# A change to a kernel

A Trainium2 kernel in Tile. Each change is traced through the code before it is run; then its result is given, and at the end why.

## The reference

~~~python
import numpy as np
def setup_inputs():
    batch, seq_len, vocab = 8, 1024, 8192
    logits = np.random.randn(batch, seq_len, vocab).astype(np.float32)
    labels = np.random.randint(0, vocab, (batch, seq_len)).astype(np.int32)
    return {
        "logits": logits,
        "labels": labels,
    }
def reference(logits: np.ndarray, labels: np.ndarray) -> np.ndarray:
    logits_max = np.max(logits, axis=-1, keepdims=True)
    exp_logits = np.exp(logits - logits_max)
    softmax = exp_logits / np.sum(exp_logits, axis=-1, keepdims=True)
    batch, seq_len, vocab = logits.shape
    one_hot = np.zeros_like(logits)
    batch_idx = np.arange(batch)[:, None]
    seq_idx = np.arange(seq_len)[None, :]
    one_hot[batch_idx, seq_idx, labels] = 1.0
    return (softmax - one_hot).astype(np.float32)
import numpy as _np_drawn
_drawn = setup_inputs
def setup_inputs():
    _np_drawn.random.seed(115843249)
    return _drawn()
~~~

## The kernel

This version passes the check below.

~~~python
from contextlib import ExitStack
import concourse.bass as bass
import concourse.tile as tile
from concourse import mybir
from concourse._compat import with_exitstack
P = 128
G = 2
SLOTS = 3
LOADS = "sssrrwwwwwwwwwwwwwwwwwwwwwwwwrrr"
STORES = "rrwrwrwrwrwrwrwrwrwrwrwrwrrrrrrr"
ORDER = "rrbbbbbbbbbbbbbbbbbbbbbbbrrrrrrr"
@with_exitstack
def kernel_body(
    ctx: ExitStack,
    tc: tile.TileContext,
    logits: bass.AP,
    labels: bass.AP,
    out: bass.AP,
):
    nc = tc.nc
    fp32 = mybir.dt.float32
    i32 = mybir.dt.int32
    i16 = mybir.dt.int16
    u8 = mybir.dt.uint8
    bf16 = mybir.dt.bfloat16
    Act = mybir.ActivationFunctionType
    Alu = mybir.AluOpType
    x_nv = logits.flatten_outer_dims()
    o_nv = out.flatten_outer_dims()
    N, V = x_nv.shape
    T = N // P
    B = T // G
    W = V // 4
    lab_bp = labels.rearrange("a b -> (a b)").rearrange("(b q) -> b q", q=G * P)
    x_b = x_nv.rearrange("(b p j) v -> b p j v", p=P, j=G)
    o_b = o_nv.rearrange("(b p j) v -> b p j v", p=P, j=G)
    const = ctx.enter_context(tc.tile_pool(name="const", bufs=1))
    psum = ctx.enter_context(tc.tile_pool(name="psum", bufs=1, space=bass.MemoryType.PSUM))
    X = const.tile([P, SLOTS, G, V], fp32)
    lab_raw = const.tile([B, G * P], labels.dtype)
    lab_f = const.tile([B, G, P], fp32)
    ident = const.tile([B, B], fp32)
    lab = const.tile([P, G, B], i32)
    part = const.tile([P, G, B], i32)
    word = const.tile([P, G, B], fp32)
    unit = const.tile([P, G, B], fp32)
    minus = const.tile([P, G, B], fp32)
    count16 = const.tile([P, W], i16)
    away = const.tile([P, W], bf16)
    m, s, r = (const.tile([P, T], fp32, name=n) for n in ("m", "s", "r"))
    hot = psum.tile([P, G, W], i32)
    lab_ps = hot[:, 0, :].bitcast(fp32)[:, :T].rearrange("p (j b) -> p j b", j=G)
    with tc.tile_critical():
        sem = tc.alloc_semaphore
        got = [[sem(f"got{i}{q}") for q in range(4)] for i in range(SLOTS)]
        put = [[sem(f"put{i}{q}") for q in range(4)] for i in range(SLOTS)]
        lab_got, dve, act, pe, pool = (sem(n) for n in ("lab_got", "dve", "act", "pe", "pool"))
        count = {}
        def run(engine, waits, counter, method, **operands):
            waits = list(dict.fromkeys(waits))
            for w in waits[:-1]:
                engine.wait_ge(*w)
            instruction = getattr(engine, method)(**operands)
            for w in waits[-1:]:
                instruction._wait_ge(*w)
            step = 16 if method == "dma_start" else 1
            instruction.then_inc(counter, step)
            count[counter.name] = count.get(counter.name, 0) + step
            return counter, count[counter.name]
        every, rows = slice(0, P), slice(0, G)
        one = [slice(j, j + 1) for j in range(G)]
        halves = [slice(i, P, 2) for i in range(2)]
        quarters = [slice(i, P, 4) for i in range(4)]
        PIECES = {
            "r": [(every, js) for js in one],
            "s": [(ps, js) for js in one for ps in halves],
            "w": [(every, rows)],
            "h": [(ps, rows) for ps in halves],
            "q": [(ps, rows) for ps in quarters],
        }
        def meets(a, b):
            sets = [[set(range(*d.indices(n))) for d, n in zip(p, (P, G))] for p in (a, b)]
            return all(x & y for x, y in zip(*sets))
        loaded, stored = {}, {}
        maxed, summed, marked, finished, freed = {}, {}, {}, {}, {}
        def load(b):
            loaded[b] = []
            before = stored.get(b - SLOTS, [])
            for q, piece in enumerate(PIECES[LOADS[b]]):
                ps, js = piece
                free = [w for other, w in before if meets(piece, other)]
                queue = nc.scalar if LOADS[b] == "s" and ps == halves[1] else nc.sync
                w = run(
                    queue, free, got[b % SLOTS][q], "dma_start",
                    out=X[ps, b % SLOTS, js, :], in_=x_b[b, ps, js, :],
                )
                loaded[b].append((piece, w))
        def store(t):
            b, j = divmod(t, G)
            stored.setdefault(b, [])
            for q, piece in enumerate(PIECES[STORES[b]]):
                ps, js = piece
                if js.stop != j + 1:
                    continue
                w = run(
                    nc.scalar, [finished[t]], put[b % SLOTS][q], "dma_start",
                    out=o_b[b, ps, js, :], in_=X[ps, b % SLOTS, js, :],
                )
                stored[b].append((piece, w))
        def row(t):
            return X[:, t // G % SLOTS, t % G, :]
        def at(tile_, t):
            return tile_[:, t % G, t // G : t // G + 1]
        def row_max(t):
            b, j = divmod(t, G)
            arrived = {w[0].name: w for piece, w in loaded[b] if meets(piece, (every, one[j]))}
            maxed[t] = run(
                nc.vector, arrived.values(), dve, "tensor_reduce",
                out=m[:, t : t + 1], in_=row(t), axis=mybir.AxisListType.X, op=Alu.max, negate=True,
            )
        def exponentials(t):
            w = run(
                nc.scalar, [maxed[t]], act, "activation",
                out=row(t), in_=row(t), func=Act.Exp, bias=m[:, t : t + 1], scale=1.0,
                accum_out=s[:, t : t + 1],
            )
            summed[t] = w
        def mark(t):
            if t >= T:
                return
            w = run(
                nc.scalar, ([made] if t < G else [freed[t - G]]) + ([marked[t - 1]] if t else []), act, "activation",
                out=away[:], in_=count16[:], func=Act.Abs, bias=at(word, t), scale=1.0,
            )
            marked[t] = run(
                nc.scalar, [w], act, "activation",
                out=hot[:, t % G, :], in_=away[:], func=Act.Relu, bias=at(unit, t), scale=at(minus, t),
            )
        def finish(t, n=1):
            w = run(nc.vector, [summed[t]], dve, "reciprocal", out=r[:, t : t + 1], in_=s[:, t : t + 1])
            bytes_ = hot[:, t % G, :].bitcast(u8)
            for i in range(n):
                c = slice(i * V // n, (i + 1) * V // n)
                last = run(
                    nc.vector, [marked[t], w] if i == 0 else [], dve, "scalar_tensor_tensor",
                    out=row(t)[:, c], in0=row(t)[:, c], scalar=r[:, t : t + 1], in1=bytes_[:, c],
                    op0=Alu.mult, op1=Alu.subtract,
                )
            finished[t] = freed[t] = last
        w_raw = run(nc.scalar, [], lab_got, "dma_start", out=lab_raw[:], in_=lab_bp)
        for b in range(SLOTS):
            load(b)
        w = run(nc.gpsimd, [], pool, "memset", ap=ident[:], constant=0.0)
        w_ident = run(
            nc.gpsimd, [w], pool, "affine_select",
            out=ident[:], in_=ident[:], compare_op=Alu.not_equal, fill=1.0,
            base=0, pattern=[[-1, B]], channel_multiplier=1,
        )
        w_made = run(
            nc.gpsimd, [], pool, "iota", out=count16[:], pattern=[[1, W]], base=0, channel_multiplier=0
        )
        step = mybir.dt.size(labels.dtype) // 4
        lab32 = lab_raw[:].bitcast(i32).rearrange("b (p j s) -> b j p s", j=G, s=step)
        w_lab = run(nc.vector, [w_raw], dve, "tensor_copy", out=lab_f[:], in_=lab32[:, :, :, 0])
        for j in range(G):
            w = run(
                nc.tensor, [w_ident, w_lab], pe, "transpose",
                out=lab_ps[:, j, :], in_=lab_f[:, j, :], identity=ident[:],
            )
        w = run(nc.vector, [w], dve, "tensor_copy", out=lab[:], in_=lab_ps)
        w = run(
            nc.vector, [w], dve, "tensor_scalar",
            out=part[:], in0=lab[:], scalar1=2, scalar2=None, op0=Alu.arith_shift_right,
        )
        w_word = run(
            nc.vector, [w], dve, "tensor_scalar",
            out=word[:], in0=part[:], scalar1=-1.0, scalar2=None, op0=Alu.mult,
        )
        w = run(
            nc.vector, [w_word], dve, "tensor_scalar",
            out=lab[:], in0=lab[:], scalar1=3, scalar2=None, op0=Alu.bitwise_and,
        )
        w = run(
            nc.vector, [w], dve, "tensor_copy", out=minus[:], in_=lab[:]
        )
        powers = [256.0**k for k in range(4)]
        w = run(
            nc.vector, [w], dve, "tensor_scalar",
            out=unit[:], in0=minus[:], scalar1=0.0, scalar2=powers[0], op0=Alu.is_equal, op1=Alu.mult,
        )
        for k in (1, 2, 3):
            w = run(
                nc.vector, [w], dve, "tensor_scalar",
                out=part[:].bitcast(fp32), in0=minus[:], scalar1=float(k),
                scalar2=powers[k], op0=Alu.is_equal, op1=Alu.mult,
            )
            w = run(
                nc.vector, [w], dve, "tensor_tensor",
                out=unit[:], in0=unit[:], in1=part[:].bitcast(fp32), op=Alu.add,
            )
        made_dve = run(
            nc.vector, [w], dve, "tensor_scalar",
            out=minus[:], in0=unit[:], scalar1=-1.0, scalar2=None, op0=Alu.mult,
        )
        nc.scalar.wait_ge(*w_made)
        made = made_dve
        row_max(0)
        exponentials(0)
        mark(0)
        mark(1)
        for b in range(B):
            t0, t1 = b * G, b * G + 1
            nxt = t1 + 1
            if ORDER[b] == "b":
                if t0 not in maxed:
                    row_max(t0)
                    exponentials(t0)
                row_max(t1)
                exponentials(t1)
                finish(t0)
                store(t0)
                mark(t0 + G)
                finish(t1)
                store(t1)
                mark(t1 + G)
                if b + SLOTS < B:
                    load(b + SLOTS)
                continue
            if t0 not in maxed:
                row_max(t0)
                exponentials(t0)
            row_max(t1)
            finish(t0)
            exponentials(t1)
            store(t0)
            mark(t0 + G)
            ahead = nxt < T and ORDER[b + 1] == "r"
            if ahead:
                row_max(nxt)
            finish(t1, 1 if t1 + 1 < T else 2)
            if ahead:
                exponentials(nxt)
            store(t1)
            mark(t1 + G)
            if b + SLOTS < B:
                load(b + SLOTS)
        for b in range(B - SLOTS, B):
            for _, w in stored[b]:
                nc.scalar.wait_ge(*w)
_INS = ['logits', 'labels']
_OUTS = [((8, 1024, 8192), 'float32')]
def kernel(**inputs):
    import numpy as _np
    import concourse.bacc as _bacc
    import concourse.tile as _tile
    from concourse import mybir as _mybir
    from concourse.bass_utils import run_bass_kernel_spmd as _run
    nc = _bacc.Bacc("TRN2", target_bir_lowering=False, num_devices=1)
    arrays, args = {}, []
    for name in _INS:
        a = _np.ascontiguousarray(inputs[name])
        if a.dtype.kind in "iu":
            a = a.astype(_np.int64)
        arrays[f"in_{name}_dram"] = a
        args.append(nc.dram_tensor(f"in_{name}_dram", a.shape, _mybir.dt.from_np(a.dtype), kind="ExternalInput").ap())
    for i, (shape, dtype) in enumerate(_OUTS):
        dt = _mybir.dt.from_np(_np.dtype(dtype))
        args.append(nc.dram_tensor(f"out_{i}_dram", shape, dt, kind="ExternalOutput").ap())
    with _tile.TileContext(nc) as tc:
        kernel_body(tc, *args)
    r = _run(nc, [arrays], core_ids=[0])
    got = tuple(r.results[0][f"out_{i}_dram"] for i in range(len(_OUTS)))
    return got[0]
~~~

## The check

Each version is built for the chip and then run in the instruction-level simulator with its race detector on. The run must end, and the outputs must be finite and agree with the reference within bounds. A version can fail by a data race, a semaphore race, a deadlock, NaN or inf, wrong values, a read of memory that it has not written, or a refusal by the build. The simulator fills memory that was never written with NaN and refuses most reads of bytes that still belong to an earlier tile. Tile gives a tile its slot at its first write; tiles of one tag take their slots in the order in which the code first writes them, while other ready work may be reordered; a deadlock over slots is found when the kernel is built. The race detector takes semaphore waits and drains, with what follows from them, as order. Queue order serves between TensorE's matmuls and transposes, except in the row-tile case below; on another engine it does not order a compute instruction's write after an earlier compute instruction's read, whatever the distance. It also counts as data races, when nothing orders them, two engines on one PSUM bank and 32-partition quadrant, reads included; two matmuls from different row tiles of one tiling mode into one bank and quadrant; and two Pool instructions in which different Q7 cores both read or both write the same 16 partitions, the cores being counted from each operand's start partition. A wait on an engine's compute instruction covers its earlier compute instructions. Most reads of SBUF or PSUM bytes last written under another tensor's name are refused, padding included.

## Change 1, to the kernel above

~~~diff
--- before.py
+++ after.py
@@ -30,7 +30,9 @@
     N, V = x_nv.shape
     T = N // P
     B = T // G
-    W = V // 4
+    C = 1664
+    D = V - C
+    W = D // 4
     lab_bp = labels.rearrange("a b -> (a b)").rearrange("(b q) -> b q", q=G * P)
     x_b = x_nv.rearrange("(b p j) v -> b p j v", p=P, j=G)
     o_b = o_nv.rearrange("(b p j) v -> b p j v", p=P, j=G)
@@ -45,10 +47,12 @@
     word = const.tile([P, G, B], fp32)
     unit = const.tile([P, G, B], fp32)
     minus = const.tile([P, G, B], fp32)
-    count16 = const.tile([P, W], i16)
+    count16 = const.tile([P, max(C, W)], i16)
+    flag = const.tile([P, C], bf16)
+    tail = const.tile([P, G, B], fp32)
     away = const.tile([P, W], bf16)
     m, s, r = (const.tile([P, T], fp32, name=n) for n in ("m", "s", "r"))
-    hot = psum.tile([P, G, W], i32)
+    hot = psum.tile([P, G, V // 4], i32)
     lab_ps = hot[:, 0, :].bitcast(fp32)[:, :T].rearrange("p (j b) -> p j b", j=G)
     with tc.tile_critical():
         sem = tc.alloc_semaphore
@@ -82,7 +86,7 @@
             sets = [[set(range(*d.indices(n))) for d, n in zip(p, (P, G))] for p in (a, b)]
             return all(x & y for x, y in zip(*sets))
         loaded, stored = {}, {}
-        maxed, summed, marked, finished, freed = {}, {}, {}, {}, {}
+        maxed, summed, inverse, marked, finished, flagged, trimmed, freed = ({} for _ in range(8))
         def load(b):
             loaded[b] = []
             before = stored.get(b - SLOTS, [])
@@ -103,7 +107,7 @@
                 if js.stop != j + 1:
                     continue
                 w = run(
-                    nc.scalar, [finished[t]], put[b % SLOTS][q], "dma_start",
+                    nc.scalar, [finished[t], trimmed[t]], put[b % SLOTS][q], "dma_start",
                     out=o_b[b, ps, js, :], in_=X[ps, b % SLOTS, js, :],
                 )
                 stored[b].append((piece, w))
@@ -130,23 +134,41 @@
                 return
             w = run(
                 nc.scalar, ([made] if t < G else [freed[t - G]]) + ([marked[t - 1]] if t else []), act, "activation",
-                out=away[:], in_=count16[:], func=Act.Abs, bias=at(word, t), scale=1.0,
+                out=away[:], in_=count16[:, :W], func=Act.Abs, bias=at(word, t), scale=1.0,
             )
             marked[t] = run(
                 nc.scalar, [w], act, "activation",
-                out=hot[:, t % G, :], in_=away[:], func=Act.Relu, bias=at(unit, t), scale=at(minus, t),
+                out=hot[:, t % G, :W], in_=away[:], func=Act.Relu, bias=at(unit, t), scale=at(minus, t),
             )
         def finish(t, n=1):
             w = run(nc.vector, [summed[t]], dve, "reciprocal", out=r[:, t : t + 1], in_=s[:, t : t + 1])
+            inverse[t] = w
             bytes_ = hot[:, t % G, :].bitcast(u8)
             for i in range(n):
-                c = slice(i * V // n, (i + 1) * V // n)
+                c = slice(i * D // n, (i + 1) * D // n)
                 last = run(
                     nc.vector, [marked[t], w] if i == 0 else [], dve, "scalar_tensor_tensor",
                     out=row(t)[:, c], in0=row(t)[:, c], scalar=r[:, t : t + 1], in1=bytes_[:, c],
                     op0=Alu.mult, op1=Alu.subtract,
                 )
             finished[t] = freed[t] = last
+        def scale_tail(t):
+            w = run(
+                nc.scalar, [inverse[t]], act, "activation",
+                out=row(t)[:, D:], in_=row(t)[:, D:], func=Act.Copy, bias=0.0, scale=r[:, t : t + 1],
+            )
+            trimmed[t] = run(
+                nc.gpsimd, [w, flagged[t]], pool, "tensor_tensor",
+                out=row(t)[:, D:], in0=row(t)[:, D:], in1=flag[:], op=Alu.subtract,
+            )
+            flag_tail(t + 1)
+        def flag_tail(t):
+            if t >= T:
+                return
+            flagged[t] = run(
+                nc.gpsimd, [trimmed[t - 1]] if t else [w_made, made], pool, "tensor_scalar",
+                out=flag[:], in0=count16[:, :C], scalar1=at(tail, t), scalar2=None, op0=Alu.is_equal,
+            )
         w_raw = run(nc.scalar, [], lab_got, "dma_start", out=lab_raw[:], in_=lab_bp)
         for b in range(SLOTS):
             load(b)
@@ -157,7 +179,7 @@
             base=0, pattern=[[-1, B]], channel_multiplier=1,
         )
         w_made = run(
-            nc.gpsimd, [], pool, "iota", out=count16[:], pattern=[[1, W]], base=0, channel_multiplier=0
+            nc.gpsimd, [], pool, "iota", out=count16[:], pattern=[[1, max(C, W)]], base=0, channel_multiplier=0
         )
         step = mybir.dt.size(labels.dtype) // 4
         lab32 = lab_raw[:].bitcast(i32).rearrange("b (p j s) -> b j p s", j=G, s=step)
@@ -172,6 +194,10 @@
             nc.vector, [w], dve, "tensor_scalar",
             out=part[:], in0=lab[:], scalar1=2, scalar2=None, op0=Alu.arith_shift_right,
         )
+        w = run(
+            nc.vector, [w], dve, "tensor_scalar",
+            out=tail[:], in0=lab[:], scalar1=-float(D), scalar2=None, op0=Alu.add,
+        )
         w_word = run(
             nc.vector, [w], dve, "tensor_scalar",
             out=word[:], in0=part[:], scalar1=-1.0, scalar2=None, op0=Alu.mult,
@@ -206,6 +232,7 @@
         made = made_dve
         row_max(0)
         exponentials(0)
+        flag_tail(0)
         mark(0)
         mark(1)
         for b in range(B):
@@ -218,9 +245,11 @@
                 row_max(t1)
                 exponentials(t1)
                 finish(t0)
+                scale_tail(t0)
                 store(t0)
+                finish(t1)
+                scale_tail(t1)
                 mark(t0 + G)
-                finish(t1)
                 store(t1)
                 mark(t1 + G)
                 if b + SLOTS < B:
@@ -232,6 +261,7 @@
             row_max(t1)
             finish(t0)
             exponentials(t1)
+            scale_tail(t0)
             store(t0)
             mark(t0 + G)
             ahead = nxt < T and ORDER[b + 1] == "r"
@@ -240,6 +270,7 @@
             finish(t1, 1 if t1 + 1 < T else 2)
             if ahead:
                 exponentials(nxt)
+            scale_tail(t1)
             store(t1)
             mark(t1 + G)
             if b + SLOTS < B:
~~~

### Trace

1. The diff, hunk by hunk.
 - Shapes: `C = 1664`, `D = V - C` = 6528, `W = D // 4` = 1632 (it was 2048).
 - Tiles: `count16` becomes [128, 1664] i16; `flag` [128, 1664] bf16 and `tail` [128, 2, 32] fp32 are new; `away` shrinks to 1632; `hot` keeps 2048 words per row.
 - Dictionaries: `inverse`, `flagged` and `trimmed` are added.
 - `store`: also waits for `trimmed[t]` (semaphore `pool`).
 - `mark`: uses columns `:W` of `count16` and `hot`.
 - `finish`: records `inverse[t]` and covers columns 0 to 6527.
 - `scale_tail`, `flag_tail`: ScalarE scales columns 6528 to 8191, Pool subtracts `flag`, and Pool then makes the next `flag`.
 - Setup: wider iota; a VectorE instruction writes `tail`; `flag_tail(0)` is called.
 - Main loop: `scale_tail` calls in both branches; in the "b" branch `mark(t0 + G)` moves after `finish(t1)`.

2. Space, in bytes per partition. X is 3·2·8192·4 = 196608. The rest: `lab_raw` 256·8 = 2048 (labels are cast to int64), `lab_f` 1024, `ident` 128, five [P,2,32] tiles 1280, `tail` 256, `count16` 3328, `flag` 3328, `away` 3264, `m`/`s`/`r` 768. That sums to 15424, and the total is 212032. The Trainium skill's SBUF page gives 224 KiB less 16 KiB of descriptor scratch, that is about 212,800. The margin is about 800 bytes, and every size is already a multiple of 32. PSUM stays at 2·2048·4 = 16 KiB. It fits, narrowly.

3. Does the column split cover each row exactly once? `c = slice(i * D // n, (i + 1) * D // n)` gives 0:6528 for n=1, and 0:3264 with 3264:6528 at t=63. The tail is `[:, D:]`, 1664 wide, matching `flag`. The bytes `finish` reads from `hot` are 0 to 6527; `mark` writes 1632 words = 6528 bytes. No unwritten PSUM byte is read. Row 1 still starts at byte 8192, bank 4, so the two rows keep separate banks.

4. Values. For a label of 7000, `word` is -1750, and `count16[:, :W]` stops at 1631, so `away` is at least 119 and Relu(unit − unit·away) is 0: the front part gets no mark. `tail` is 7000 − 6528 = 472, and `flag` is 1 at count 472, column 7000. For a label of 6527, `word` is -1631, marked in the front; `tail` is -1 and never matches. For 6528, `word` is -1632 and the nearest distance is 1, giving 0, while `tail` = 0 matches. Counts to 1663 and these differences are exact in fp32, and 0/1 is exact in bf16. The boundary closes on both sides.

5. Who writes `tail`, and is `lab` intact then? The chain is copy to `lab`, shift to `part`, then `out=tail[:], in0=lab[:]` waiting on the shift, then `word` waiting on `tail`. `word` reads `part`, an earlier VectorE instruction covered by that wait. The in-place `bitwise_and` on `lab` waits on `w_word`, which follows the read by `tail`. `flag_tail(0)` waits on `[w_made, made]`: `made` is the last setup instruction on VectorE, covering `tail`, and `w_made` is pool count 3, the iota. Both inputs are ordered.

6. New operands. Pool's `tensor_scalar` takes i16 from SBUF, an fp32 [128,1] scalar and writes bf16 to SBUF; `tensor_tensor` takes fp32 and bf16 and writes fp32. None touches PSUM, which Pool cannot reach. The ScalarE Copy has an immediate bias and a [128,1] `scale`, a form that the ScalarE page allows; Copy is one of the filler functions in every table set. All partitions start at 0, so each Q7 core stays on its own 16. No PSUM operand enters the new code and no accumulation in bf16 occurs.

7. Can ScalarE's in-place scaling read the tail before Exp has landed? `scale_tail` waits on `inverse[t]`; that reciprocal carries `[summed[t]]`, the Exp's own completion. So both X and `r` are ready when it starts. VectorE may be running `finish(t)` at the same time on the same row, but only on columns below 6528; the byte ranges are disjoint. Pool's subtraction waits on `w`, the Copy. This closes on `[inverse[t]]` and `[w, flagged[t]]`.

8. Is `flag` a single buffer with a hazard? Counts on `pool`: memset 1, affine_select 2, iota 3, flag(0) 4, trim(0) 5, flag(1) 6, trim(1) 7. flag(1) waits for 5 (`[trimmed[t - 1]]`), so the overwrite follows the read; trim(1) waits for 6. A middle trip, t=30: flag(30) is count 64, trim(30) is 65, flag(31) waits for 65. At t=63 the trim is 131 and `flag_tail(64)` returns. Both branches call `scale_tail` with t0 then t1, so every `trimmed[t - 1]` and `flagged[t]` exists. One engine alone increments `pool`, and in order.

9. Does a store see the whole row? For an "r" piece at b=0, `[finished[0], trimmed[0]]` covers VectorE's front and Pool's tail. For a "w" piece (b=3), the store is issued only at j=1: t=7 waits on `finished[7]` and `trimmed[7]`. `finished[6]` is earlier on VectorE, and `trimmed[6]` precedes flag(7), on which trim(7) waits. Row 6's ScalarE Copy is under trim(6). Both rows are complete. The next load of the slot waits on `stored[b - SLOTS]` entries that meet it, so it follows the last tail access too.

10. Reordered `mark` in the "b" branch, b=2: ScalarE sees exp(4), exp(5), Copy(4), store(4), Copy(5), mark(6), store(5), mark(7). mark(6) needs `freed[4]`, already set by `finish(4)`, and `marked[5]`. mark(7) needs `freed[5]` and `marked[6]`, which guards `away`. No key is missing and no bank is written while `finish` reads it: `hot` row 0 is rewritten only after `freed[4]`.

11. Could the longer chain form a cycle? ScalarE at store(t) waits for Pool's trim(t), which waits for an earlier ScalarE Copy and an earlier Pool flag. Copy(t) waits for VectorE's reciprocal, which waits for an Exp issued before Copy on ScalarE. In the "r" branch at b=0, VectorE's finish(1) waits for exp(1), issued before Copy(0) and store(0), and for mark(1), issued before the loop. At b=26, `row_max(nxt)` needs only loads issued at b=24 on sync, held by stores of batch 24. At b=31, `ahead` is false and `finish(63, 2)` runs. Every wait points to something issued earlier, so program order itself is a valid schedule.

12. Forecast: no fault was found. The tightest number is the spare SBUF, about 800 bytes. The riskiest access is ScalarE and Pool rewriting `row(t)[:, D:]` beside VectorE's work on the same row; it closes on `c` ending at D, the `[inverse[t]]` wait and the store's `[finished[t], trimmed[t]]`. The version is expected to pass.

Verdict before the run: it passes the check (chance of passing: 88 in 100).

### Result

The version passed the check. It also gave the right result on a Trainium2 chip.

## Why change 1 passed

A near version failed with a data race:

~~~text
RaceCondition: Single-core race (core 0)
READ(count16_70) without proper synchronization with prior op WRITE(count16_70) which is Pool instruction #8, but this READ is only synchronized with Pool instructions through #7.
Prior Instruction I-97 :  PL Iota out=[dt.int16@count16_70_set:[[1664, 128], [1, 1664]]] pattern=[[1, 1664]] base=0 channel_multiplier=0  update:S[pool]++1
[cut]
~~~

From that version to this one:

~~~diff
--- before.py
+++ after.py
@@ -53,5 +53,5 @@
     away = const.tile([P, W], bf16)
     m, s, r = (const.tile([P, T], fp32, name=n) for n in ("m", "s", "r"))
-    hot = psum.tile([P, G, W], i32)
+    hot = psum.tile([P, G, V // 4], i32)
     lab_ps = hot[:, 0, :].bitcast(fp32)[:, :T].rearrange("p (j b) -> p j b", j=G)
     with tc.tile_critical():
@@ -139,5 +139,5 @@
             marked[t] = run(
                 nc.scalar, [w], act, "activation",
-                out=hot[:, t % G, :], in_=away[:], func=Act.Relu, bias=at(unit, t), scale=at(minus, t),
+                out=hot[:, t % G, :W], in_=away[:], func=Act.Relu, bias=at(unit, t), scale=at(minus, t),
             )
         def finish(t, n=1):
@@ -167,5 +167,5 @@
                 return
             flagged[t] = run(
-                nc.gpsimd, [trimmed[t - 1] if t else made], pool, "tensor_scalar",
+                nc.gpsimd, [trimmed[t - 1]] if t else [w_made, made], pool, "tensor_scalar",
                 out=flag[:], in0=count16[:, :C], scalar1=at(tail, t), scalar2=None, op0=Alu.is_equal,
             )
~~~

The easiest place to break was the first `flag_tail(0)`. It reads `count16[:, :C]`, which the Pool iota wrote, so Pool needs a wait on that iota. Here `[trimmed[t - 1]] if t else [w_made, made]` supplies it. Later flags are covered through `trimmed[t - 1]`.

The near version waited on `made` alone. `made` is a VectorE count. Its chain goes back through the transposes to `w_ident`, that is to `affine_select`, but never to the iota issued after it. That fits the message: the Iota is Pool instruction #8, and the READ is synchronized only through #7. The message is cut before it names the reader. `flag_tail(0)` is the likely one, because `mark` reads `count16` behind `nc.scalar.wait_ge(*w_made)`, which stood in the starting kernel too and ordered its only readers of `count16`.

The deciding rule comes from the message: Pool's queue order alone did not count as order for this read after write. The Trainium skill's GPSIMD page warns of stale reads between different Q7 cores. Both operands here start at partition 0, so each core reads its own 16 partitions, and that page does not show harm on a chip for the near version (not run).

The trace in hindsight. Step 5 decided it, with `flag_tail(0)` waiting on `[w_made, made]`. Step 9 is false in "a "w" piece (b=3)": `STORES` begins "rrwr", so batch 3 is "r". The first "w" is batch 2, stored at t=5 under `finished[5]` and `trimmed[5]`; the same argument then holds. Step 10 is false in "store(4)" among what ScalarE sees: batch 2 is "w", so at j=0 `js.stop != j + 1` skips it and no DMA is issued until store(5). Step 1 is false in "wider iota": its pattern goes from 2048 counts to `max(C, W)` = 1664, so the iota is narrower than before. None of these slips touches the verdict. The space total, 212032 with about 800 bytes spare, recounts correctly, and the pass settles that the build accepts it.

To carry over. When a change adds a Pool reader of a tile that another Pool instruction fills, check that its waits reach that very producer, since a wait reached through VectorE may cover only the earlier Pool instructions.
